# A change to a kernel

A Trainium2 kernel in Tile. Each change is traced through the code before it is run; then its result is given, and at the end why.

## The inputs

From the reference program:

~~~python
D_MODEL = 1024
BATCH = 1
SEQ = 1024
DEPTH = 1
GRID_W = 64
HEAD_DIM = 64
D_MIX = D_MODEL
C_WIDTH = D_MIX // 4
A_WIDTH = ((D_MIX - C_WIDTH) // 2 // HEAD_DIM) * HEAD_DIM
B_WIDTH = D_MIX - C_WIDTH - A_WIDTH
A_HEADS = A_WIDTH // HEAD_DIM
B_HEADS = B_WIDTH // HEAD_DIM
NA_KH = 8
NA_KW = 16
POOL_WINDOWS = (2, 4, 8, 16)
N_POOL_GROUPS = 4
POOL_CH = C_WIDTH // N_POOL_GROUPS
R_W = 32
R_A = 32
R_G = 64
DECAY_SCALE = math.exp(-0.5)
GN_EPS = 64e-5
IN_WIDTH = 3 * A_WIDTH + 3 * B_WIDTH + R_W + R_A + R_G + C_WIDTH
N_GROUPS = 4
EXPERTS_PER_GROUP = 8
N_EXPERTS = N_GROUPS * EXPERTS_PER_GROUP
TOP_K = 2
D_EXPERT = 512
MOE_BLOCK = 128
ALPHA = (2 * DEPTH) ** 0.25
BETA = (8 * DEPTH) ** -0.25
LN_EPS = 1e-5
NEG_INF = -1e30
kernel_name = "hybrid_natten_rwkv7_pool_hmoe_encoder"
~~~

The reference program's inputs, by name, type and shape:

~~~text
x: float32 [1, 1024, 1024]
c: float32 [1, 1024]
w_mod: float32 [1, 1024, 6144]
b_mod: float32 [1, 6144]
w_in: float32 [1, 1024, 2688]
na_rpb: float32 [1, 6, 15, 31]
rw_conv: float32 [1, 3, 1152]
rw_w0: float32 [1, 2, 384]
rw_w_up: float32 [1, 2, 32, 384]
rw_a0: float32 [1, 2, 384]
rw_a_up: float32 [1, 2, 32, 384]
rw_g_up: float32 [1, 64, 384]
rw_k_k: float32 [1, 384]
rw_k_a: float32 [1, 384]
rw_r_k: float32 [1, 6, 64]
rw_gn_gain: float32 [1, 384]
rw_gn_bias: float32 [1, 384]
pool_w: float32 [1, 4, 64, 64]
pool_scale: float32 [1, 256]
w_out: float32 [1, 1024, 1024]
ln1_gain: float32 [1, 1024]
ln1_bias: float32 [1, 1024]
ln2_gain: float32 [1, 1024]
ln2_bias: float32 [1, 1024]
moe_w_group: float32 [1, 1024, 4]
moe_b_group: float32 [1, 4]
moe_w_expert: float32 [1, 1024, 32]
moe_b_expert: float32 [1, 32]
moe_w_gate: float32 [1, 32, 1024, 512]
moe_w_up: float32 [1, 32, 1024, 512]
moe_w_down: float32 [1, 32, 512, 1024]
~~~

## The kernel

This version passes the check below. Parts that the changes do not touch are left out, as marked.

~~~python
import itertools
import math
from contextlib import ExitStack, nullcontext
import numpy as np
import concourse.bass as bass
import concourse.tile as tile
from concourse import mybir
F32 = mybir.dt.float32
F32R = mybir.dt.float32r
I32 = mybir.dt.int32
AF = mybir.ActivationFunctionType
OP = mybir.AluOpType
AX = mybir.AxisListType
PSUM = bass.MemoryType.PSUM
DRAM = bass.MemoryType.DRAM
D = 1024
S = 1024
# ... lines 18 to 24 left out
NB, NPRE, NX, NY, NP = 3, 3, 4, 3, 50
NEG = -1e30
_CONST_COLS = {}
def _consts():
# ... lines 29 to 91 left out
    add("ecol", np.stack([p, 4 * p, np.where(p < NPRE, p, 0), p >= NPRE, p == 0], axis=1))
    add("m3", np.broadcast_to((128 * np.arange(8)[:, None] + np.array([0, 32, 64])).reshape(1, 24), (128, 24)))
    add("before", np.broadcast_to(2 * np.arange(1, 16) + (3 - NPRE), (128, 15)))
# ... lines 95 to 107 left out
class Builder:
# ... lines 109 to 152 left out
    def load_w(self, wp, c0, to=None):
# ... lines 154 to 157 left out
        hi, lo = ((to or wp).tile([128, D], F32, name=n, bufs=3).bitcast(F32R).rearrange("p (k n) -> p k n", k=8)
# ... lines 159 to 180 left out
    def phase1(self):
# ... lines 182 to 185 left out
        self.wd = dt("wd", 2, 3, 128, 2, 1040)
# ... lines 187 to 189 left out
        with ExitStack() as ctx:
# ... lines 191 to 197 left out
            with pool("xs", 2, side="right") as xs:
# ... lines 199 to 209 left out
                for tt in range(8):
                    xt = (xs.tile([128, D], F32, name="xt", bufs=XTB) if tt < XTB else
                          wp.tile([128, D], F32, name=("w_h", "w_l")[tt % 2]))
# ... lines 213 to 343 left out
    def norm_rows(self, pool, src, sums, junk, dst, gain, bias, alone, out_sum):
        nc, n = self.nc, -1.0 / D
# ... lines 346 to 351 left out
        nc.scalar.activation(mv[:, 2:3], mv[:, 1:2], AF.Sqrt, bias=self.eps[:, 0:1], scale=1.0 / D)
# ... lines 353 to 382 left out
    def pool_branch(self, st, ps, g, h):
# ... lines 384 to 388 left out
        W = S + 16
        a = st.tile([128, W], F32, name="pa", bufs=1)
        b = st.tile([128, W], F32, name="pb", bufs=1)
        nc.vector.tensor_add(a[:, 1:W], h[:, 0:W - 1], h[:, 1:W])
        cur, other, lo, hi = a, b, 1, W
# ... lines 394 to 408 left out
        y = st.tile([128, W], F32, name="pa", bufs=1)[:, 0:S]
# ... lines 410 to 451 left out
    def lora(self, ps, lb):
        nc, C = self.nc, self.C
        for d in range(2):
# ... lines 455 to 462 left out
            for ct in range(3):
# ... lines 464 to 479 left out
                nc.sync.dma_start(self.wd[d, ct], wf)
# ... lines 481 to 490 left out
    def natten(self, hp, at, ps):
# ... lines 492 to 494 left out
        for h in range(2):
            src = bass.AP(tensor=self.rpbd.tensor, offset=self.rpbd.offset + (2 * hp + h) * 15 * 8192 + 63,
# ... lines 497 to 568 left out
    def rwkv_prep(self, hp, pp, ps, exact):
# ... lines 570 to 618 left out
        for d in range(2):
            incl = slice(1, 65) if d == 0 else slice(0, 64)
            excl = slice(0, 64) if d == 0 else slice(1, 65)
            for nh in range(2):
                ns = slice(512 * nh, 512 * nh + 512)
                wa = pp.tile([128, 2, 8, 65], F32, name="wa", bufs=2)
                nc.sync.dma_start(wa.rearrange("p a c j -> p a (c j)"), self.wd[d, hp][:, :, 520 * nh:520 * nh + 520])
# ... lines 626 to 684 left out
    def rwkv_solve(self, am, rp, first=False):
# ... lines 686 to 701 left out
        T = rp.tile([128, 32, 32], F32, name="T")
# ... lines 703 to 717 left out
    def rwkv_inverse(self, am, t, rp, tp, ps):
# ... lines 719 to 737 left out
        for g in range(4):
            lo, y1 = self.lo, self.y1
# ... lines 740 to 747 left out
            for h in range(2):
                for b in range(2):
                    nc.scalar.activation(y1[Q(h, b), :, Q(h, 1 - b)], py[Q(h, b), :, 0:32], AF.Copy, scale=-1.0)
            px = ps.tile([128, 4, 64], F32, name="g")
            for j in range(4):
                c = 4 * g + j
                nc.tensor.matmul(px[:, j], y1[:, j], te[:, c:c + 2].rearrange("p c s -> p (c s)"), start=True, stop=True)
# ... lines 755 to 758 left out
    def rwkv_scan(self, hp, am, tt, rp, ps, after, yp=None):
# ... lines 760 to 782 left out
        def direction(d):
            B, K = slice(64 * d, 64 * d + 64), slice(64 - 64 * d, 128 - 64 * d)
            at = lambda step: divmod(step if d == 0 else 15 - step, 4)
            def start(step):
                g, j = at(step)
# ... lines 788 to 790 left out
                for h in range(2):
                    nc.tensor.matmul(p[B, 0, H[h]], am[:, j, h, B], sv[:, j, H[h]], start=h == 0, stop=step == 0,
                                     skip_group_check=True)
                return p
            def output(step, p, S0):
                g, j = at(step)
# ... lines 797 to 814 left out
            for step in range(16):
                g, j = at(step)
                zr, sv, bt = group(d, g)
                if j == (2 if d == 0 else 1) and step < 12:
# ... lines 819 to 825 left out
                if S0 is not None and step < 15:
# ... lines 827 to 837 left out
                last = step, p, S0
                if step == 15:
# ... lines 840 to 842 left out
                pn = start(step + 1)
                yield
                sn = self.sn[d][step % 2]
# ... lines 846 to 852 left out
                yield "step"
            output(*last)
        def run():
# ... lines 856 to 858 left out
            while live:
                ends = 0
                for it in list(live):
# ... lines 862 to 865 left out
                    ends += got == "step"
# ... lines 867 to 904 left out
    def phase3_weights(self, p3, wp, mk):
        nc, I = self.nc, self.I
        self.wo = []
        for k in range(8):
            w = mk.tile([128, D], F32, name=("m_l", "m_h")[k % 2])
            r = 128 * (0, 1, 2, 3, 4, 6, 7, 5)[k]
            nc.sync.dma_start(w, I["w_out"][0, r:r + 128, :])
            self.wo.append(self.split(wp, w, [128, D], f"wo{k}", 1, (nc.gpsimd, nc.vector)[WOE[k]]))
        self.rows = p3.tile([128, 3, D], F32, name="rows")
        nc.sync.dma_start(self.rows[:, 2], self.rows_d[2])
        for i, nm in enumerate(("ln1_gain", "ln1_bias")):
            nc.sync.dma_start(self.rows[:, i], I[nm][0:1, :].to_broadcast([128, D]))
# ... lines 917 to 922 left out
    def phase3(self, p3, wo, mk, ps):
        nc, tc, I, C = self.nc, self.tc, self.I, self.C
        rows = self.rows
        with ExitStack() as ctx:
            def first(x, **k):
                p = ctx.enter_context(tc.tile_pool(name=f"w{x}", bufs=1, reuse_waits="tile", **k))
                w = p.tile([128, 3 * 4096 + x * D], F32, name=f"w{x}")
# ... lines 930 to 935 left out
            row1 = wk.tile([128, D], F32, name="row1", bufs=1)
            g1 = wk.tile([128, D], F32, name="g1", bufs=1)
            def load(tt):
                ts = slice(128 * tt, 128 * tt + 128)
                m = mk.tile([128, 7, 128], F32, name="m", bufs=MB)
                got = nc.sync.dma_start(m, self.mixd[:, :, ts].rearrange("k p t -> p k t")).ins
                t = wk.tile([128, D], F32, name="t", bufs=4)
                nc.sync.dma_start(t, I["x"][0, ts, :])
                if tt == 0:
                    nc.sync.dma_start(g1, self.rows_d[0])
                    nc.sync.dma_start(row1, self.rows_d[1])
                return m, t, got
            loaded = [load(tt) for tt in range(LA)]
            alone = lambda tt: tt >= ALONE
            def project(tt):
                if tt + LA < 8:
                    loaded.append(load(tt + LA))
                m, t, got = loaded[tt]
                mh, ml = (mk.tile([128, D], F32, name=n).bitcast(F32R).rearrange("p (k t) -> p k t", k=8)
# ... lines 955 to 976 left out
            def norms(tt, x1, sm, cum):
                ts = slice(128 * tt, 128 * tt + 128)
                u = wk.tile([128, D], F32, name="u", bufs=3)
# ... lines 980 to 1013 left out
    def route_tile(self, tt, pl, cum, wk, ps):
# ... lines 1015 to 1065 left out
        if cum is not None:
            new = tile(32, "cum")
            V.tensor_add(new, cum, A)
            return new
        return A
    def router(self, tc):
        nc, I = self.nc, self.I
        self.rtc = tc
        with ExitStack() as ctx:
            p = ctx.enter_context(tc.tile_pool(name="rt", bufs=1))
            ps = ctx.enter_context(tc.tile_pool(name="psr", bufs=2, space=PSUM))
            self.expert_load(2, (self.wg[2], self.wu[2], self.wd[2]), range(3))
            self.route(p, ps)
    def route(self, p, ps):
# ... lines 1080 to 1091 left out
        low = p.tile([1, NPRE], I32, name="low")
        for x in range(NPRE):
# ... lines 1094 to 1106 left out
        V.scalar_tensor_tensor(nB, C["kbase"], NPRE - 0.5, nB, op0=OP.is_gt, op1=OP.mult)
# ... lines 1108 to 1110 left out
        V.tensor_scalar(tot[:, 1:2], tot[:, 1:2], float(NPRE - 1), None, op0=OP.add)
# ... lines 1112 to 1116 left out
        V.tensor_scalar(col(5), col(3), 2.0, float(3 - NPRE) + 4096.0, op0=OP.mult, op1=OP.add)
# ... lines 1118 to 1142 left out
        V.tensor_scalar(w[E, 0:15], C["before"][E], col(1), None, op0=OP.is_le)
# ... lines 1144 to 1147 left out
        V.scalar_tensor_tensor(col(2), col(1), float(NPRE), col(2), op0=OP.add, op1=OP.add)
# ... lines 1149 to 1181 left out
        w3, ty, ex = T(24), T(8), T(8)
        V.tensor_scalar(w3[E], C["m3"][E], cnt[E, 32:33], None, op0=OP.is_lt)
        V.tensor_reduce(ty[E], w3[E].rearrange("p (a b) -> p a b", b=3), axis=AX.X, op=OP.add)
        V.tensor_scalar(ex[E], ty[E], 1.0, None, op0=OP.min)
        V.scalar_tensor_tensor(ty[E], ex[E], ec(1), ty[E], op0=OP.mult, op1=OP.add)
# ... lines 1187 to 1195 left out
        V.tensor_tensor(cl[:, 0:NPRE], cl[:, 0:NPRE], low, op=OP.max)
# ... lines 1197 to 1199 left out
        new = p.tile([1, NP], I32, name="new")
        V.tensor_tensor(new[:, 0:NP - NB], ce[:, NB:NP], ce[:, 0:NP - NB], op=OP.not_equal)
        V.tensor_tensor(cl[:, NB:NP], cl[:, NB:NP], new[:, 0:NP - NB], op=OP.mult)
# ... lines 1203 to 1222 left out
    def mixer(self, ctx, tc):
# ... lines 1224 to 1229 left out
        with pool("ps2", space=PSUM) as ps0:
            with ExitStack() as left:
# ... lines 1232 to 1234 left out
                with pool("ri", side="right") as ri, pool("at", side="right") as at:
                    self.lo = ri.tile([128, 4, 128], F32, name="lo")
                    self.y1 = ri.tile([128, 4, 128], F32, name="y1")
                    self.sn = [[rp.tile([128, 128], F32, name=f"sn{d}{i}") for i in range(2)] for d in range(2)]
                    for t in [self.lo, self.y1] + self.sn[0] + self.sn[1]:
# ... lines 1240 to 1262 left out
    def plan(self, am, ri, rp, ps, bank, fill):
# ... lines 1264 to 1277 left out
        for hp in range(3):
            y, scan = then
            for i, _ in enumerate(scan):
                if hp and i == OUT:
                    self.rwkv_out(*old, rp, ps, ri)
# ... lines 1283 to 1298 left out
            if hp < 2:
                old = hp, y
# ... lines 1301 to 1303 left out
    def experts(self):
# ... lines 1305 to 1308 left out
        wg, wu, wd = self.wg, self.wu, self.wd
        idx, code, ident, xg = self.idx, self.code, self.C["ident"], self.xg
        y = sb("m_y", [128, NY, D])
        g2 = sb("m_g2", [128, D])
# ... lines 1313 to 1317 left out
        of = [w[:, i] for w in (wd[0], wd[1]) for i in range(4)]
        xT = sb("m_xT", [128, 8, 128])
        sil = sb("m_sil", [128, 512])
        junk = wd[2][:, 0]
        h = sb("m_h", [128, 512])
        hT = sb("m_hT", [128, 512])
        pgu = [pt(f"m_pgu{i}") for i in range(2)]
        pT = [pt(f"m_pT{i}") for i in range(2)]
        ph = pt("m_ph")
        py = [pt(f"m_py{i}") for i in range(2)]
        sems = {}
        names = ["T0", "T1", "xT", "gu0", "gu1", "sil", "h", "ht", "hs", "y0", "y1", "e0", "e1", "late", "g2", "o"]
        names += [f"l{i}" for i in range(8)] + ["x1a", "x1b", "tail_pe", "tail_act", "tail_dve"]
        names += [f"{w}{b}" for w in "GUD" for b in range(NB)]
        names += [f"xg{b}" for b in range(NX)] + [f"sc{b}" for b in range(NY)]
        for n in names:
            sems[n] = ctx.enter_context(nc.semaphore("m_" + n))
        sem = sems.__getitem__
        W = [I["moe_w_gate"][0], I["moe_w_up"][0], I["moe_w_down"][0]]
        SIZES = ((3, 128), (2, 64), (1, 32))
        SURE = S * 2 // 128
        def size(e, g):
            return e.snap(e.value_load(code[0:1, g:g + 1], min_val=0, max_val=3))
        def if_any(e, c, g, f):
            if c is None:
                return
            if g < SURE:
                f()
            else:
                with e.If(c > 0):
                    f()
        def by_size(e, c, f):
            for v, t in SIZES:
                with e.If(c == v):
                    f(t)
        def go_on(e, g, new, end, step):
            if g + 1 < SURE:
                step(g + 1)
            elif g + 1 == NP:
                end()
            else:
                with e.If(new == 0):
                    end()
                with e.If(new > 0):
                    step(g + 1)
        def pipeline(e, rows, head, down, turn):
            def step(g, old, c):
                new = size(e, g + 1) if g + 1 < NP else None
                by_size(e, c, lambda t: head(g, t))
                if new is not None:
                    by_size(e, new, lambda t: rows(g + 1, t))
                if g and down:
                    by_size(e, old, lambda t: down(g - 1, t))
                if turn:
                    by_size(e, c, lambda t: turn(g, t))
                go_on(e, g, new, lambda: down and by_size(e, c, lambda t: down(g, t)), lambda k: step(k, c, new))
            c = size(e, 0)
            by_size(e, c, lambda t: rows(0, t))
            step(0, None, c)
        def wait(e, name, v):
            if v:
                e.wait_ge(sem(name), v)
        tail = self.tail_plan(sem, yall, x1a, of, ls, gain, bias, [(pgu[0], pgu[1]), tuple(pT), tuple(py)], junk)
        with nc.Block() as blk:
            @blk.sync
            def _(e):
                sent = []
                def load(dst, src, name, n, on=None):
                    if len(sent) >= 2:
                        e.wait_ge(*sent[-2])
                    e.dma_start(dst, src, cond=on).then_inc(sem(name), 16)
                    sent.append((sem(name), 16 * n))
                def finish(g):
                    for x in sent[-3:]:
                        e.wait_ge(*x)
                    wait(e, "T1", g + 1)
                    for i, n in enumerate(("ln2_gain", "ln2_bias")):
                        e.dma_start(self.late[:, i], I[n][0:1, :].to_broadcast([128, D])).then_inc(sem("late"), 16)
                    wait(e, "gu1", g - (g - 2) % NB + 1)
                    for i, w in enumerate((wg[2], wu[2])):
                        e.dma_start(w.rearrange("p (t k) n -> p t (k n)", k=2),
                                    self.x1d[512 * i:512 * i + 512, :].rearrange("(t p) d -> p t d", p=128)
                                    ).then_inc(sem("x1" + "ab"[i]), 16)
                    for k in range(g - NY + 1, g + 1):
                        wait(e, f"sc{k % NY}", 16 * (k // NY + 1))
# ... lines 1403 to 1428 stand in the diff
                e.wait_ge(sem("o"), 128)
            @blk.gpsimd
            def _(e):
                off = lambda a: bass.IndirectOffsetOnAxis(ap=a, axis=0)
                c = []
                def gather(g, c):
                    by_size(e, c, lambda t: e.indirect_dma_start(
                        out=xg[0:t, g % NX], out_offset=None, in_=self.u2d, in_offset=off(idx[0:t, g:g + 1]),
                        bounds_check=S - 1, oob_is_err=False).then_inc(sem(f"xg{g % NX}"), 16))
                def rows_out(g, c):
                    def send(t):
                        e.wait_ge(sem("e0"), g + 1)
                        e.wait_ge(sem("e1"), g + 1)
                        e.indirect_dma_start(
                            out=self.ys_d, out_offset=off(idx[0:t, NP + g:NP + g + 1]), in_=y[0:t, g % NY], in_offset=None,
                            bounds_check=2 * S + NPRE - 1, oob_is_err=False).then_inc(sem(f"sc{g % NY}"), 16)
                    by_size(e, c, send)
                def landed(g):
                    wait(e, f"sc{g % NY}", 16 * (g // NY + 1))
                def step(g, c):
                    rows_out(g, c[0])
                    if g + NX < NP:
                        c = c + [size(e, g + NX)]
                        def refill():
                            wait(e, "T1", g + 1)
                            gather(g + NX, c[NX])
                        if_any(e, c[NX], g + NX, refill)
                    go_on(e, g, c[1] if g + 1 < NP else None, lambda: [landed(k) for k in range(g - NY + 1, g + 1)],
                          lambda k: step(k, c[1:]))
                for g in range(NX):
                    c.append(size(e, g))
                    gather(g, c[g])
                step(0, c)
            @blk.tensor
            def _(e):
                mm = e.matmul
                def rows(g, t):
                    e.wait_ge(sem(f"xg{g % NX}"), 16 * (g // NX + 1))
                    for hf in range(2):
                        for j in range(4):
                            k = 4 * hf + j
                            i = e.transpose(pT[hf][:, t * j:t * j + t], xg[0:t, g % NX, k:D:8], ident[0:t, 0:t])
                        i.then_inc(sem(f"T{hf}"), 1)
                def parts(b, t):
                    return (((0, wu[b], 0), (64, wg[b], 0)) if t == 64 else
                            ((0, wu[b], 0), (32, wu[b], 256), (64, wg[b], 0), (96, wg[b], 256)))
                def head(g, t):
                    b, n = g % NB, g // NB + 1
                    e.wait_ge(sem("xT"), 2 * g + 2)
                    e.wait_ge(sem(f"G{b}"), 16 * n)
                    e.wait_ge(sem(f"U{b}"), 16 * n)
                    if t == 128:
                        for q in range(2):
                            for w, o in ((wg[b], 0), (wu[b], 256)):
                                for k in range(8):
                                    i = mm(pgu[q][:, o:o + 256], xT[:, k], w[:, k, 256 * q:256 * q + 256],
                                           start=k == 0, stop=k == 7)
                            i.then_inc(sem(f"gu{q}"), 1)
                    else:
                        n = 8 * t
                        e.sem_inc(sem("gu0"), 1)
                        for k in range(8):
                            for o, w, c in parts(b, t):
                                i = mm(pgu[0][o:o + t, 0:n], xT[:, k, 0:t], w[:, k, c:c + n], start=k == 0, stop=k == 7)
                        i.then_inc(sem("gu1"), 1)
                def turn(g, t):
                    e.wait_ge(sem("h"), 2 * g + 2)
                    n, r = (512, 128) if t == 128 else (8 * t, 64)
                    for j in range(n // 128):
                        i = e.transpose(ph[:, r * j:r * j + r], h[0:r, 128 * j:128 * j + 128], ident[0:r, 0:r])
                    i.then_inc(sem("ht"), 1)
                def down(g, t):
                    b = g % NB
                    e.wait_ge(sem("hs"), g + 1)
                    wait(e, "e0", g)
                    wait(e, "e1", g)
                    e.wait_ge(sem(f"D{b}"), 16 * (g // NB + 1))
                    if t == 128:
                        for f in range(4):
                            for nh in range(2):
                                i = mm(py[nh], hT[:, 128 * f:128 * f + 128], wd[b][:, f, 512 * nh:512 * nh + 512],
# ... lines 1510 to 1512 left out
                    else:
                        n = 8 * t
                        for a in range(64 // t):
                            for j in range(n // 128):
                                f = a * n // 128 + j
                                for o in range(0, 128, t):
                                    c = o // t * n
                                    i = mm(py[0][o:o + t, 0:n], hT[:, 64 * j + t * a:64 * j + t * a + t],
                                           wd[b][:, f, c:c + n], start=f == 0, stop=f == 3)
# ... lines 1522 to 1563 left out
            def _(e):
                def head(g, t):
                    wait(e, "ht", g)
# ... lines 1567 to 1578 left out
    def tail_plan(self, sem, yall, x1a, of, ls, gain, bias, banks, junk):
# ... lines 1580 to 1587 left out
        hs = [slice(0, 512), slice(512, D)]
# ... lines 1589 to 1610 left out
        def mean(tt):
            op("dve", "mean", tt, [("sum1", tt)], lambda e: e.tensor_scalar(
                col(tt, 12), col(tt, 0), col(tt, 1), -1.0 / D, op0=OP.add, op1=OP.mult))
# ... lines 1614 to 1619 left out
        def deviation(tt):
            op("act", "sq", tt, [("mean", tt)], lambda e: e.activation(junk, of[tt], AF.Square, bias=col(tt, 12),
                                                                      accum_out=col(tt, 13)))
            op("act", "sd", tt, [("sq", tt)], lambda e: e.activation(col(tt, 14), col(tt, 13), AF.Sqrt, bias=eps,
                                                                    scale=1.0 / D))
# ... lines 1625 to 1667 left out
def build(nc, I, out):
    dram = lambda n, shape, dt=F32: nc.dram_tensor(n, shape, dt, kind="Internal").ap()
    b = Builder(nc, I, out)
    b.x1d = dram("x1_s", (S, D))
    b.u2d = dram("u2_s", (S, D))
    b.ys_d = dram("ys_s", (2 * S + NPRE, D))
    b.rows_d = dram("rows_s", (4, 128, D))
# ... lines 1675 to 1685 left out
    with ExitStack() as ctx:
# ... lines 1687 to 1695 left out
        assert n >= NX * D
        b.xg = sbr("m_xg", [128, NX, D])
        sbr("gapr", [128, n - NX * D])
        assert at(sbr("hold1", [128, 12288])) == at(w1)
        b.wg, b.wu, b.wd = zip(*[b.expert_views(w[:, 0:12288].rearrange("p (i n) -> p i n", i=3))
# ... lines 1701 to 1707 left out
def kernel(**inputs):
# ... lines 1709 to 1712 left out
    for name in _INS + ["consts"]:
        a = _CONSTS if name == "consts" else np.ascontiguousarray(inputs[name])
        arrays[f"in_{name}_dram"] = a
        I[name] = nc.dram_tensor(f"in_{name}_dram", a.shape, mybir.dt.from_np(a.dtype), kind="ExternalInput").ap()
    out = nc.dram_tensor("out_0_dram", (1, S, D), F32, kind="ExternalOutput").ap()
# ... lines 1718 to 1720 left out
~~~

## The check

Each version is built for the chip and then run in the instruction-level simulator with its race detector on. The run must end, and the outputs must be finite and agree with the reference within bounds. A version can fail by a data race, a semaphore race, a deadlock, NaN or inf, wrong values, a read of memory that it has not written, or a refusal by the build. The simulator fills memory that was never written with NaN and refuses most reads of bytes that still belong to an earlier tile. Tile gives a tile its slot at its first write; tiles of one tag take their slots in the order in which the code first writes them, while other ready work may be reordered; a deadlock over slots is found when the kernel is built.

## Change 1, to the kernel above

~~~diff
--- before.py
+++ after.py
@@ -1403,26 +1403,38 @@
                     for tt in range(8):
                         e.dma_start(yall[tt], self.ys_d[256 * tt:256 * tt + 256, :].rearrange("(t j) n -> t j n", j=2)
                                     ).then_inc(sem(f"l{tt}"), 16)
-                def step(g):
+                def load_down(g, ex):
+                    if g < NPRE:
+                        e.sem_inc(sem(f"D{g}"), 16)
+                    else:
+                        wait(e, "y1", max(g - NB + 1, 0))
+                        load(wd[g % NB], W[2][bass.ds(ex[1], 1)].rearrange("o (j p) n -> p (o j) n", p=128),
+                             f"D{g % NB}", g // NB + 1, ex[0])
+                def step(g, old):
                     b, n = g % NB, g // NB + 1
                     new = size(e, g + 1) if SURE <= g + 1 < NP else None
+                    ex = None
                     if g < NPRE:
-                        for x in "GUD":
+                        for x in "GU":
                             e.sem_inc(sem(f"{x}{b}"), 16)
                     else:
                         on = e.snap(e.value_load(code[0:1, 2 * NP + g:2 * NP + g + 1], min_val=0, max_val=1)) > 0
                         ev = e.snap(e.value_load(code[0:1, NP + g:NP + g + 1], min_val=0, max_val=31))
+                        ex = on, ev
                         gu = lambda w: w[bass.ds(ev, 1)].rearrange("o (p k) n -> p (o k) n", k=8)
                         wait(e, "gu1", max(g - NB + 1, 0))
                         load(wg[b], gu(W[0]), f"G{b}", n, on)
                         load(wu[b], gu(W[1]), f"U{b}", n, on)
-                        wait(e, "y1", max(g - NB + 1, 0))
-                        load(wd[b], W[2][bass.ds(ev, 1)].rearrange("o (j p) n -> p (o j) n", p=128), f"D{b}", n, on)
+                    if g:
+                        load_down(g - 1, old)
                     m = len(sent)
-                    go_on(e, g, new, lambda: finish(g), step)
+                    def end():
+                        load_down(g, ex)
+                        finish(g)
+                    go_on(e, g, new, end, lambda k: step(k, ex))
                     del sent[m:]
                 e.dma_start(g2, self.rows_d[3]).then_inc(sem("g2"), 16)
-                step(0)
+                step(0, None)
                 for tt in range(8):
                     e.wait_ge(*tail.at("add", tt))
                     e.dma_start(self.out[0, 128 * tt:128 * tt + 128, :], of[tt]).then_inc(sem("o"), 16)
~~~

### Trace

1. The diff, hunk by hunk.
 - New `load_down(g, ex)`: `D{g}` increment for g < 3, else wait on `y1`, then a DMA into `wd[g % NB]` counted on `D{g % NB}`.
 - `step(g)` becomes `step(g, old)`. `ex = on, ev` carries the condition and expert index to the next trip.
 - The prefetched case increments only G and U.
 - The wd load leaves the own trip. `load_down(g - 1, old)` runs after the G and U loads of trip g.
 - `go_on` gets `end` (the last down load, then `finish`) and `lambda k: step(k, ex)`.
 - The start call is `step(0, None)`. No pool, tag, shape, bank or new semaphore is touched.

2. First trips, with NB = NPRE = 3.
 - Trip 0: G0 and U0 get 16, and `if g:` is false.
 - Trip 1: G1 and U1 get 16, then `load_down(0, None)` gives D0 16. `None` is never indexed because g < NPRE.
 - Trip 2: G2, U2, then D1.
 - Trip 3: waits `gu1` >= 1, loads wg[0] and wu[0] with n = 2, then D2 gets 16.
 - Trip 4: waits `gu1` >= 2, loads wg[1] and wu[1], then `load_down(3)` waits `y1` >= 1 and loads wd[0] with D0 target 32.
 
 The index inside `load_down` is that of the block itself, so buffer, semaphore and target match those TensorE uses: `e.wait_ge(sem(f"D{b}"), 16 * (g // NB + 1))` with b = g % NB. These counts hold.

3. Does the later wd load starve TensorE into a cycle? The TensorE order in `pipeline` is head(g), rows(g+1), down(g-1), turn(g). Head(g) needs G and U of g. Sync issues them after `gu1` >= g-2, which is head(g-3), and that head sits behind down(g-5) at most. The wd load of g-5 is issued in trip g-4. `load_down(g-1)` waits for `y1` >= g-3, which is down(g-4), and its weights went out in trip g-3. Every wait points to something issued earlier, so these pipeline waits form no cycle.

4. Can the wd DMA overwrite weights in use? For block 4, wd[1] is written after `y1` >= 2, so down(1) has finished reading. The line that increments `y1` falls in the omitted part of `down`, but the target for each block is the same formula as before the move. The wait moved together with its load.

5. The throttle inside `load`: `if len(sent) >= 2: e.wait_ge(*sent[-2])`. This is a Python list filled while instructions are emitted, so its content must match what has been issued on the path being executed. Straight-line trips 3 to 15:
 - Trip 3 leaves [G3, U3].
 - Trip 4: G4 waits G3, U4 waits U3, D3 waits G4. The list is [G3, U3, G4, U4, D3].
 - Trip 5: G5 waits U4, U5 waits D3, D4 waits G5.
 
 Each waited entry was issued earlier on the same path. In these trips `go_on` takes `step(g + 1)` directly, because g + 1 < SURE = 1024 * 2 // 128 = 16.

6. Trip 15 is the first where `go_on` reaches the branches: g + 1 = 16 is not below SURE and is not NP = 50. The emitted order is:
 - `with e.If(new == 0): end()`
 - `with e.If(new > 0): step(g + 1)`
 
 After `load_down(14)` the list ends [..., G15, U15, D14], and m is its length. `end()` is called in Python first. It runs `load_down(15, ex)`, whose `load` executes `sent.append((sem(name), 16 * n))`. Here b = 15 % 3 = 0 and n = 15 // 3 + 1 = 6, so the entry is (D0, 96). `finish` only reads `sent`.

7. Is that entry removed before the other branch is emitted? `del sent[m:]` stands after the `go_on` call, so it acts only when both branches are emitted. In the former code the end callback was `finish(g)`, which appends nothing, so the list was clean at that point. Now `step(16, ex)` is emitted with the list ending [G15, U15, D14, D15], although the D15 DMA stands only inside the `new == 0` branch.

8. Follow trip 16 on the `new > 0` path.
 - After the `gu1` wait, `load(wg[1], ..., "G1", 6, on)` waits on `sent[-2]` = D14, that is D2 >= 80. D14 was issued in trip 15, so this passes. The G16 entry is appended.
 - `load(wu[1], ..., "U1", 6, on)` waits on `sent[-2]` = D15, that is D0 >= 96.
 
 Value of D0 on this path: blocks 0, 3, 6, 9 and 12 give 5 * 16 = 80. The sixth increment of 16 belongs to block 15. Its DMA on this path is `load_down(g - 1, old)` in trip 16, placed after the wu load in the same sync stream. No other printed line increments D0. The sync queue therefore waits for a DMA that it has itself to issue later.

9. Does something else free it? TensorE can run head(15), because G15 and U15 were issued. After that, down(15) needs D0 >= 96 and head(16) needs U1 >= 96, and both come only from the blocked sync stream. A conditional DMA that is skipped does not help, since the instruction itself is not reached.

10. Is the `new > 0` path taken at g = 15? There are 2048 assignments over 32 experts and a block holds at most 128 rows, so exactly 16 blocks would need every block completely full. The use of NP = 50 positions and of sizes 128, 64 and 32 shows that partly filled blocks are the normal case. With routed inputs averaging 64 rows per expert, more than 16 blocks are practically certain. The routing code that orders them is left out in part, but that does not change the count argument.

11. Remaining place: `finish` waits for `sent[-3:]`. On the end path this is now U_g, D_{g-1}, D_g instead of G_g, U_g, D_g. Is G_g left unwaited before wg is reused? The load of D_{g-1} itself waited on `sent[-2]` = G_g, so it is covered. The reuse of wg[2] and wu[2] is also behind the `gu1` wait. That place closes.

12. Build side: `on` and `ev` are snapped outside the branches and are used one trip later in nested code, so their definitions precede the uses. The DMA is of the same form on the same engine. The Trainium skill does not say how many registers such values may hold. Nothing printed shows a refusal.

13. Weighing. The moved load is sound in its data waits, its semaphore counts and its straight-line order. The fault is the emission-time list: an entry appended inside the `new == 0` branch leaks into the `new > 0` branch. From trip 16 the sync engine waits for D0 >= 96 before the only instruction on that path that can bring it there. This is independent of timing, and it is met before any tail access. The forecast is a hang in the expert loop.

Verdict before the run: it deadlocks (chance of passing: 4 in 100).

### Result

The version deadlocked.

~~~text
DeadlockException: Deadlock detected!
simulate(): machine quiescent with 44 timeline(s) still parked — deadlock:
  core 0 I-11495: parked on SemWait { wait: SyncWait { sync_type: semaphore, id: 135, ant_name: Some("m_D0"), wait_mode: sem_ge_imm, wait_value: Some(96), wait_reg: None }, receive_overhead_ns: 0 }
  core 0 I-15131: parked on SemWait { wait: SyncWait { sync_type: semaphore, id: 111, ant_name: Some("m_e0"), wait_mode: sem_ge_imm, wait_value: Some(16), wait_reg: None }, receive_overhead_ns: 8 }
  core 0 I-21292: parked on SemWait { wait: SyncWait { sync_type: semaphore, id: 133, ant_name: Some("m_U1"), wait_mode: sem_ge_imm, wait_value: Some(96), wait_reg: None }, receive_overhead_ns: 29 }
[cut]
~~~

## Trying a fix

Step 8 found it: "m_D0" parked at 96 is the leaked D15 entry that the U1 load of trip 16 waits on; "m_U1" at 96 is head(16), as in step 9. The entry must leave `sent` before `step(16)` is emitted, yet stay until `finish` reads it.

~~~diff
--- before.py
+++ after.py
@@ -1432,4 +1432,5 @@
                         load_down(g, ex)
                         finish(g)
+                        del sent[m:]
                     go_on(e, g, new, end, lambda k: step(k, ex))
                     del sent[m:]
~~~

Each `end()` now leaves the list as it was at `m`, so the U load of trip 16 waits on G16, issued just before it. `finish` still waits for the last three loads, and the D load before them waited for G of the last trip. The remaining risk is a fault in the tail or in left-out lines that the hang hid; counts and space are unchanged. Chance of passing: 91 in 100.

The patched version passed the check.

The run confirms that the deadlock is gone; it does not test the line on a chip. The patch cures the fault.

The forecast errs twice. "so the U load of trip 16 waits on G16" is false: with D14, G16 in the list, `sent[-2]` is D14. "the D load before them" is false too: the D load that waited for G of the last trip g is D_{g-1}, itself one of the last three.

## Why change 1 failed

The deciding rule comes from the code: a wait must name a count that the executed path can reach without first passing that wait, while `sent` follows the order of emission. Before the change the end callback was `finish(g)` alone, which only read the list, so the sibling branch saw nothing foreign.

A chip would be harmed too: the emitted wait cannot be met, and the Trainium skill's "Debugging Trainium Hangs" names unsatisfiable semaphore waits as a cause of hangs.

The trace in hindsight. Steps 7 and 8 decided it, and they hold: the entry leaks past `end()`, and the load of `wu[1]` in trip 16 waits for it. In the patched version that load waits on D14, whose target is 80 and whose DMA was issued in trip 15.

One clause of step 5 is false at its edge: it says that in trips 3 to 15 `go_on` calls `step(g + 1)` directly, but that holds only for g up to 14, since at g = 15 the test 16 < SURE fails. Step 6 states this correctly, and the verdict does not depend on the slip.

Step 10 rested on routing lines left out and on a likelihood. The stop on `m_D0` settles that the `new > 0` branch was taken at g = 15. The register doubt of step 12 is settled for this build, since the version reached the simulator. Its clause that `on` and `ev` are snapped outside the branches is false from trip 16 on: there they are snapped inside the `new > 0` branch that holds the trip, still before their uses.

To carry over. When a load is moved into a callback that is emitted inside one runtime branch, check every build-time list it appends to: an entry left there can make the sibling branch wait for an increment that its own path has not issued.
